# A change to a kernel

A Trainium2 kernel in raw Bass. Each change is traced through the code before it is run; then its result is given, and at the end why.

## The inputs

From the reference program:

~~~python
D_MODEL = 1024
BATCH = 1
SEQ = 256
DEPTH = 2
GRID_W = 64
CTX_LEN = 256
N_MIXERS = 2
HEAD_DIM = 64
NORM_EPS = 1e-6
ATTN_SCALE = HEAD_DIM ** -0.5
A_HEADS = 16
A_KV_HEADS = 4
A_GROUP = A_HEADS // A_KV_HEADS
A_WIDTH = A_HEADS * HEAD_DIM
A_KV_WIDTH = A_KV_HEADS * HEAD_DIM
A_IN = 2 * A_WIDTH + 2 * A_KV_WIDTH
ROPE_THETA = 10000.0
ROPE_AXIS_DIM = HEAD_DIM // 2
ROPE_HALF = ROPE_AXIS_DIM // 2
Q_BLOCK = 128
B_HEADS = 16
B_WIDTH = B_HEADS * HEAD_DIM
B_IN = 4 * B_WIDTH
WIN_R = 8
WIN_C = 16
N_A_LAYERS = (DEPTH + N_MIXERS - 1) // N_MIXERS
N_B_LAYERS = DEPTH // N_MIXERS
N_HEADS = 16
HEAD_DIM_2 = D_MODEL // N_HEADS
MOBA_BLOCK = 256
MOBA_TOPK = 3
N_BUCKETS = 32
MAX_DISTANCE = 128
D_FF = 2816
N_EXPERTS = 8
TOP_K = 2
D_FF_EXPERT = 3584
N_DENSE = (DEPTH + 1) // 2
N_MOE = DEPTH // 2
RMS_EPS = 1e-6
NEG_BIG = -1e30
_drawn_inputs = setup_inputs
def setup_inputs(seed=0):
    out = dict(first_inputs(seed))
    for name, value in second_inputs(seed + 1).items():
        if name != "x":
            out[name + "_2"] = value
    return out
def setup_inputs(seed=0):
    import zlib
    import numpy as np
    out = dict(_drawn_inputs(seed))
    spreads = {}
    factors = {'norm_g': 8.0,
     'a_q_norm_g': 4.456,
     'a_k_norm_g': 8.0,
     'b_rpb': 34.095,
     'final_norm_2': 7.937}
    for name, (base, spread) in spreads.items():
        noise = np.random.default_rng([zlib.crc32(name.encode()), seed]).standard_normal(out[name].shape)
        drawn = base * np.exp(spread * noise) if base else spread * noise
        out[name] = __import__('jax').numpy.asarray(drawn.astype(out[name].dtype))
    for name, factor in factors.items():
        out[name] = (out[name] * factor).astype(out[name].dtype)
    return out
~~~

## The kernel

This version passes the check below. Parts that the changes do not touch are left out, as marked.

~~~python
from contextlib import ExitStack
import numpy as np
import concourse.bass as bass
from concourse import mybir
ALU = mybir.AluOpType
ACT = mybir.ActivationFunctionType
AX = mybir.AxisListType
F32 = mybir.dt.float32
F32R = mybir.dt.float32r
I32 = mybir.dt.int32
U32 = mybir.dt.uint32
P = 128
D = 1024
CH = D // P
TOK = 256
TT = TOK // P
# ... lines 17 to 19 left out
GRID_W = 64
# ... lines 21 to 33 left out
TILE = 32
# ... lines 35 to 38 left out
SLOTS = WIDE * TILE
MORE = NARROW * TILE
# ... lines 41 to 52 left out
def shape_constants():
# ... lines 54 to 62 left out
    c0 = np.clip(col - 8, 0, GRID_W - 16)[:, None]
    kc = np.arange(GRID_W)[None, :]
    near = np.where((kc >= c0) & (kc < c0 + 16), 0.0, NEG)
# ... lines 66 to 85 left out
def build(nc, A, out):
# ... lines 87 to 94 left out
    def one_unit(name, w, cb, half):
        at.setdefault(name, len(units))
        unit_at[name, cb, half] = len(units)
        rows, cols = slice(half * 512, half * 512 + 512), slice(cb * 512, cb * 512 + 512)
# ... lines 99 to 128 left out
    def columns_by_half(name, w):
        at[name] = len(units)
        for half in range(2):
            for cb in range(2):
                unit_at[name, cb, half] = len(units)
                rows, cols = slice(half * 512, half * 512 + 512), slice(cb * 512, cb * 512 + 512)
# ... lines 135 to 210 left out
    def fill(st, j, part=None):
# ... lines 212 to 216 left out
        if part is None:
            return steps[first:first + sum(PIECES[j])]
        first += sum(PIECES[j][:part])
        return steps[first:first + PIECES[j][part]]
    def pairs_at(j, part=None):
        parts = OUT_PAIRS.get(j, ([], [], []))
        return parts[part] if part is not None else parts[0] + parts[1] + parts[2]
    def step_unit(name, pos, half):
        return unit_at[name, BLOCK_ORDER[name][pos] if name in BLOCK_ORDER else pos, half]
    def units_ready(st, i):
        name, out = filled[st]
        done = unit_at[name, QKV_ORDER[1], 1] + 1
        for j in range(i + 1):
            for _, pos, half, k in fill(st, j):
# ... lines 231 to 248 left out
    with top:
# ... lines 250 to 256 left out
        bank = [top.enter_context(nc.psum_tensor(f"bank{i}", [P, 512], F32)) for i in range(8)]
# ... lines 258 to 268 left out
        minus_half = sb("minus_half", [P, 8])
# ... lines 270 to 401 left out
        def hidden_chunks(p, j):
            q0, n = hidden_rows[CH * p + j]
            return [(q, q - PASSES[p][0] // P) for q in range(q0, q0 + n)]
        def turned_hidden(p, q, t):
            first, width = PASSES[p]
            g, k = divmod(q, width // P)
            c = WIDE * PASSES[0][1] * p + t * width + k * P + g * TILE
            return act_t[:, c:c + TILE]
# ... lines 410 to 413 left out
        def result_bank(t, last=False):
# ... lines 415 to 465 left out
        def attended(part, st, p):
            if st == "b":
                return (att_b_hi, att_b_lo)[part][:, p, 0:TOK]
            if st in filled:
                return (att_hi, att_lo)[part][:, p, :]
            ring = (h_hi, h_lo)[part]
            return ring[:, p % PAIRS, p // PAIRS * TOK:(p // PAIRS + 1) * TOK]
        def query_operand(st, h, q0):
            par = h % 2 * HD
            return {"a": q_a, "b": q_b}.get(st, q_2)[par:par + HD, h // 2, q0:q0 + P]
        def key_operand(st, h, k0, n):
            par = h % 2 * HD
            if st == "a":
                return k_a[par:par + HD, h // 4, k0:k0 + n]
            return (k_b if st == "b" else k_2)[par:par + HD, h // 2, k0:k0 + n]
# ... lines 481 to 484 left out
        norm_tiles = {"n0": 4, "n1": 4, "f1": 2, "n2": 2, "n3": 2, "n4": 2, "n5": 2, "n6": 2}
        whole = ("n0", "n1", "n2", "n3", "n4")
        rooted_late = ("n2", "n3", "n4")
        signals = {"squares": norm_tiles, "mean": {st: 1 for st in norm_tiles}, "root": {st: 1 for st in norm_tiles},
# ... lines 489 to 496 left out
        for role in ("scores", "prob", "prob_turned", "prob_t", "mixed"):
# ... lines 498 to 500 left out
        stage_sem = {role: sem(role) for role in signals}
# ... lines 502 to 504 left out
        S_BANK = {"a": [4, 5, 6, 3], "b": [4, 5], "s": [4, 5], "m": [4, 5]}
# ... lines 506 to 560 left out
        def _(sp):
# ... lines 562 to 584 left out
            def load_t5_bias():
                sp.wait_ge(sem("t5_rows_stored"), 16)
                for h in range(HEADS):
                    for t, c0, n, dst in t5_bias(h):
# ... lines 589 to 602 left out
            for n in range(NS):
                if n == 2:
                    for tokens, src in ((slice(0, TT), A["x"]), (slice(TT, 2 * TT), A["ctx"])):
# ... lines 606 to 649 left out
        def _(act):
# ... lines 651 to 700 left out
            def norm_squares(st, tiles, x_done):
                for t in range(tiles):
# ... lines 703 to 707 left out
            def norm(st, tiles, x_done, read_before, midway=None):
                if x_done:
                    norm_squares(st, tiles, x_done)
# ... lines 711 to 713 left out
                for c in range(CH):
                    if midway and c == CH // 2:
                        midway()
                    if l is not None and c % 2:
# ... lines 718 to 721 left out
                        for w in range(tiles // TT):
                            cols = slice(w * TOK, (w + 1) * TOK)
# ... lines 724 to 729 left out
                    nc.scalar.activation(h_hi[:, c, 0:tiles * P], work[:, c % 2, 0:tiles * P], ACT.Copy).then_inc(stage_sem["h_hi"], 1)
# ... lines 731 to 756 left out
            def attention_by_two(st):
                plan = plans[st]
                ends, n = group_ends(st), len(plan)
                for j in range(n // 2 + 6):
                    for i in (2 * j, 2 * j + 1):
                        if i >= n:
                            continue
                        s = bank[S_BANK[st][i % 4]]
# ... lines 765 to 767 left out
                        for g, (t, q0, k0, nk, c0) in enumerate(plan[i][1]):
                            last = nc.scalar.activation(prob_slot(i)[:, c0:c0 + nk], s[:, c0:c0 + nk], ACT.Exp,
# ... lines 770 to 783 left out
            def attention_b(evac):
                plan = plans["b"]
                for j in range(B_ROUNDS + 3):
# ... lines 787 to 789 left out
                    for u, i in ((2 * j - 2, 2 * j), (2 * j - 1, 2 * j + 1)):
                        if 0 <= u < len(plan):
# ... lines 792 to 795 left out
                        if i < len(plan):
# ... lines 797 to 799 left out
                            nc.scalar.activation(prob_slot(i), bank[S_BANK["b"][i % 2]][:], ACT.Exp, bias=negmax[:, i % 4, 0:1],
# ... lines 801 to 806 left out
            def attention_filled(st, evac):
                if st == "s":
                    nc.scalar.preload_act_table_set("natural_log_exp_and_others")
                def evacuate_part(j, part):
                    for name, pos, half, i in fill(st, j, part):
                        if half and QKV_ORDER[pos] >= 4:
                            evacuate(name, pos, i, evac)
                for j in range(PAIRS + 3):
                    units_now = (2 * j, 2 * j + 1) if j < PAIRS else ()
                    evacuate_part(j - 1, 2)
                    if st == "s":
                        for i in units_now:
                            act.wait_ge(*reached("s", "scores", i + 1))
                            nc.scalar.activation(softplus_slot(i), bank[S_BANK["s"][i % 2]][:, 0:T5W], ACT.Abs).then_inc(sem("s_abs"), 1)
# ... lines 821 to 826 left out
                    else:
                        for i in units_now:
# ... lines 829 to 831 left out
                            for g, (t, q0, k0, nk, c0) in enumerate(plans["m"][i][1]):
                                last = nc.scalar.activation(prob_slot(i)[:, c0:c0 + nk], bank[S_BANK["m"][i % 2]][:, c0:c0 + nk], ACT.Exp,
# ... lines 834 to 873 left out
            def turn_a(cb):
                mods("a_in", cb)
                if 1 <= cb <= 3:
                    for tt in range(4):
# ... lines 878 to 880 left out
                        cols = slice(tt * P, (tt + 1) * P)
# ... lines 882 to 943 left out
            def squares(st, tiles, x_done, scratch):
                for t in range(tiles):
# ... lines 946 to 954 left out
            act.wait_ge(*reached("n5", "root", 1))
# ... lines 956 to 1007 left out
            squares("n6", TT, lambda t: (sem("x_added"), 4 * t + 4), lambda t: xs[:, TT + t, :])
            act.wait_ge(sem("y_gained"), 1)
            act.wait_ge(*reached("n6", "root", 1))
            nc.scalar.activation(xs[:, TT, :], xs[:, 0, :], ACT.Copy, scale=stat[:, 8:9]).then_inc(sem("y_done"), 1)
        @block.vector
        def _(dve):
# ... lines 1014 to 1033 left out
            nc.vector.memset(minus_half[:], -0.5).then_inc(sem("cleared"), 1)
# ... lines 1035 to 1045 left out
                last = nc.vector.tensor_scalar(gate_sel[:, r, :], ones[:, 0:P], spread[:, r:r + 1], None, ALU.mult)
            last.then_inc(sem("gate_sel_ready"), 1)
            for w in range(2):
                for t in range(TT):
                    cos = work[:, 1, t * HD:(t + 1) * HD]
                    sin = work[:, 1, (TT + t) * HD:(TT + t + 1) * HD]
                    nc.vector.tensor_tensor(rope[:, 2 * w, t, :], cos, qk_g[:, w, :], ALU.mult)
                    g4 = qk_g[:, w, :].rearrange("p (a h i) -> p a h i", a=2, h=2)
                    s4 = sin.rearrange("p (a h i) -> p a h i", a=2, h=2)
                    o4 = rope[:, 2 * w + 1, t, :].rearrange("p (a h i) -> p a h i", a=2, h=2)
                    for half in range(2):
                        last = nc.vector.tensor_tensor(o4[:, :, half, :], s4[:, :, half, :], g4[:, :, 1 - half, :], ALU.mult)
            last.then_inc(sem("rope_ready"), 1)
            def add_mod_bias(q):
                l, blocks = MODS[q]
                dve.wait_ge(sem("mod_turned"), rows_turned.index(q) + 1)
                turned = mod_bank(q)[:, 0:16].rearrange("p (c s w) -> p s c w", s=2, w=2)
                for s, cb in enumerate(blocks):
                    b = vec_t[:, V_BMOD + 24 * l + 4 * cb:V_BMOD + 24 * l + 4 * cb + 4]
                    last = nc.vector.tensor_tensor(mod[:, l, 4 * cb:4 * cb + 4, :], turned[:, s],
                                                   b.unsqueeze(2).broadcast_to([P, 4, 2]), ALU.add)
                last.then_inc(sem("mod_ready"), 1)
            def gains(l, half):
                n = 2 * l + half + 1
                dve.wait_ge(sem("mod_ready"), n)
                c = slice(4 * half, 4 * half + 4)
                for w in range(2):
                    last = nc.vector.scalar_tensor_tensor(gain[:, l, c, w], mod[:, l, CH + 4 * half:CH + 4 * half + 4, w], 1.0,
                                                          vec_t[:, V_NORM + CH * l + 4 * half:V_NORM + CH * l + 4 * half + 4],
                                                          ALU.add, ALU.mult)
                last.then_inc(sem("gain_ready"), 1)
                dve.wait_ge(sem("gain_ready"), n)
            def roots(st, tiles):
                dve.wait_ge(*reached(st, "squares", tiles))
                v, r = stat[:, 4:4 + tiles], stat[:, 8:8 + tiles]
                nc.vector.tensor_scalar(v, stat[:, 0:tiles], 1.0 / D, EPS, ALU.mult, ALU.add).then_inc(stage_sem["mean"], 1)
                dve.wait_ge(*reached(st, "root", 1))
                return r
            def norm_diag(st, tiles):
                r = roots(st, tiles)
                for t in range(tiles):
                    nc.vector.tensor_scalar(diag[:, t, :], eye, r[:, t:t + 1], None, ALU.mult).then_inc(stage_sem["diag"], 1)
            def late_norm(st):
                for c in range(CH):
                    dve.wait_ge(*reached(st, "h_hi", c + 1))
                    nc.vector.scalar_tensor_tensor(h_lo[:, c, 0:TOK], late_turned(c), late_gain(st, c), h_hi[:, c, 0:TOK].bitcast(F32),
                                                   ALU.mult, ALU.subtract).then_inc(stage_sem["h_lo"], 1)
            def late_diag(st):
                for t in range(TT):
                    nc.vector.tensor_scalar(diag[:, t, :], eye, late_root(st)[:, t:t + 1], None, ALU.mult).then_inc(stage_sem["diag"], 1)
            def keep_root(st):
                dve.wait_ge(*reached(st, "root_spread", 1))
                nc.vector.tensor_copy(root_row, bank[4][:, 0:TOK]).then_inc(stage_sem["root_kept"], 1)
                dve.wait_ge(*reached(st, "root_kept", 1))
            def evacuate_qk(name, pos, i, flip):
                cb = QKV_ORDER[pos]
                g = group_at[name] + sum(blocks_of[name][:pos]) + i
                dve.wait_ge(product, g + 1)
                b, c = bank[g % 4][:, 0:TOK], cb % 2 * 4 + i
                by_tile = lambda ap: ap.rearrange("p (t n) -> p t n", t=TT)
                if cb >= 2:
                    ins = nc.vector.tensor_tensor(k_2[:, c, :], b, root_row, ALU.mult)
                else:
                    turn = (lambda ap: by_tile(ap)[:, :, ::-1]) if flip else by_tile
                    ins = nc.vector.scalar_tensor_tensor(by_tile(q_2[:, c, :]), turn(b), HD ** -0.5, turn(root_row), ALU.mult, ALU.mult)
                ins.then_inc(emptied["dve"], 1)
            def norm(st, tiles, scale, shift, read_before, midway=None, early=None):
                if st != "n0":
                    norm_diag(st, tiles)
                if read_before is not None:
                    wait_used(dve, read_before)
                width = tiles * P
# ... lines 1118 to 1124 left out
                for c in range(CH):
# ... lines 1126 to 1134 left out
                    for w in range(tiles // TT):
                        cols = slice(w * TOK, (w + 1) * TOK)
# ... lines 1137 to 1157 left out
            def attention_by_two(st, gate, read_before):
                plan = plans[st]
                ends, n = group_ends(st), len(plan)
                wait_used(dve, read_before)
                for j in range(n // 2 + 7):
                    for i in (2 * j, 2 * j + 1):
                        if i >= n:
                            continue
                        h, segs, _ = plan[i]
                        s = bank[S_BANK[st][i % 4]]
                        dve.wait_ge(*reached(st, "scores", i + 1))
                        if i >= 4:
                            dve.wait_ge(*reached(st, "exp", i - 3))
                        nc.vector.tensor_reduce(negmax[:, i % 4, 0:len(segs)], s[:].rearrange("p (g n) -> p g n", g=len(segs)), AX.X, ALU.max,
                                                negate=True).then_inc(stage_sem["negmax"], 1)
                    if 0 < j <= n // 2:
                        u = 2 * (j - 1)
                        segs = plan[u][1]
                        two = slice(u % 4, u % 4 + 2)
                        dve.wait_ge(*reached(st, "exp", u + 2))
                        then(nc.vector.reciprocal(inv[:, two, 0:len(segs)], total[:, two, 0:len(segs)]), "dve_step")
                        for i in (u, u + 1):
                            for g, (t, q0, k0, nk, c0) in enumerate(segs):
                                pr = prob_slot(i)[:, c0:c0 + nk]
# ... lines 1182 to 1198 left out
            def attention_b(gate):
                plan = plans["b"]
                for j in range(B_ROUNDS + 3):
                    if j < B_ROUNDS:
                        for i in (2 * j, 2 * j + 1):
                            h, segs, _ = plan[i]
                            s = bank[S_BANK["b"][i % 2]]
                            dve.wait_ge(*reached("b", "scores", i + 1))
                            dve.wait_ge(sem("b_bias_ready"), h + 1)
                            nc.vector.tensor_tensor(s[:, 0:TOK], s[:, 0:TOK], near_bias(h)[:, segs[0][0], :], ALU.add)\
# ... lines 1209 to 1214 left out
                        two = slice(u % 4, u % 4 + 2)
# ... lines 1216 to 1232 left out
            def attention_filled(st, gate):
                def evacuate_part(j, part):
                    for name, pos, half, i in fill(st, j, part):
                        if half and QKV_ORDER[pos] < 4:
                            evacuate_qk(name, pos, i, st == "m")
                for j in range(PAIRS + 3):
# ... lines 1239 to 1247 left out
                    if st == "s":
                        for i in units_now:
                            a, s = softplus_slot(i), bank[S_BANK["s"][i % 2]]
# ... lines 1251 to 1260 left out
                        for i in units_now:
                            o, s = weight_slot(i), bank[S_BANK["s"][i % 2]]
                            dve.wait_ge(sem("s_softplus"), i + 1)
                            nc.vector.tensor_tensor(o, s[:, 0:T5W], o, ALU.subtract).then_inc(sem("s_log_weight"), 1)
                    else:
                        for i in units_now:
                            h, segs, _ = plans["m"][i]
                            s = bank[S_BANK["m"][i % 2]]
                            dve.wait_ge(sem("t5_bias_landed"), 32 * HEADS)
                            dve.wait_ge(*reached("m", "scores", i + 1))
                            for t, c0, nk, b in t5_bias(h):
                                ins = nc.vector.tensor_tensor(s[:, c0:c0 + nk], s[:, c0:c0 + nk], b, ALU.add)
                            ins.then_inc(sem("m_bias_used"), 1)
                        for i in units_now:
                            s = bank[S_BANK["m"][i % 2]]
# ... lines 1276 to 1278 left out
                            for g, (t, q0, k0, nk, c0) in enumerate(plans["m"][i][1]):
                                last = nc.vector.tensor_reduce(negmax[:, i % 4, g:g + 1], s[:, c0:c0 + nk], AX.X, ALU.max, negate=True)
# ... lines 1281 to 1292 left out
                    if st == "m" and units_now:
                        u = 2 * j
                        two, segs = slice(u % 4, u % 4 + 2), plans["m"][u][1]
                        dve.wait_ge(*reached("m", "exp", u + 2))
                        then(nc.vector.reciprocal(inv[:, two, 0:len(segs)], total[:, two, 0:len(segs)]), "dve_step")
                        for i in units_now:
                            for g, (t, q0, k0, nk, c0) in enumerate(segs):
                                pr = prob_slot(i)[:, c0:c0 + nk]
# ... lines 1301 to 1305 left out
            def residual(name, st, tiles, gates):
                g0 = group_at[name]
                for cb in range(2):
                    split(at[name] + 4 if name in ("b_out", "o0", "o1") else beyond(unit_at[name, cb, 1], 1 if (name, cb) == ("a_out", 1) else 2))
                    cols = slice(cb * 512, (cb + 1) * 512)
                    for t in range(tiles):
                        g = g0 + cb * tiles + t
# ... lines 1313 to 1426 left out
            dve.wait_ge(*reached("n2", "root", 1))
# ... lines 1428 to 1537 left out
            dve.wait_ge(*reached("n5", "root", 1))
# ... lines 1539 to 1597 left out
            def visit(v, groups, last):
# ... lines 1599 to 1613 left out
                for t in range(TT):
                    dst = pick_g[:, t, 0:groups * P].rearrange("p (a b s) -> p a b s", a=groups, b=4)
                    src = slot_number[:, 0:groups * TILE].rearrange("p (a s) -> p a s", a=groups).unsqueeze(2)
                    ins = nc.vector.tensor_scalar(dst, src.broadcast_to([P, groups, 4, TILE]), now[:, t:t + 1], now[:, 4 + t:5 + t],
# ... lines 1618 to 1646 left out
            def gain_row(t):
                dve.wait_ge(*reached("n6", "squares", t + 1))
                nc.vector.tensor_tensor(xs[:, t, :], xs[:, t, :], gate_b[:, 1, :], ALU.mult).then_inc(sem("y_gained"), 1)
            gain_row(0)
            dve.wait_ge(*reached("n6", "squares", TT))
            nc.vector.tensor_scalar(stat[:, 4:4 + TT], stat[:, 0:TT], 1.0 / D, EPS, ALU.mult, ALU.add).then_inc(stage_sem["mean"], 1)
            gain_row(1)
            dve.wait_ge(*reached("n6", "root", 1))
# ... lines 1655 to 1657 left out
        def _(pool):
            def root(st, tiles):
                pool.wait_ge(*reached(st, "mean", 1))
                c = TT if st == "n2" else 0
                nc.gpsimd.tensor_tensor(stat[:, 8 + c:8 + c + tiles], stat[:, 4 + c:4 + c + tiles], minus_half[:, 0:tiles], ALU.pow)\
                  .then_inc(stage_sem["root"], 1)
            pool.wait_ge(sem("cleared"), 4)
            root("n0", 4)
            for j in range(12):
                heads = 8 if j < 8 else 4
                pool.wait_ge(sem("a_qk_mean"), j + 1)
                nc.gpsimd.tensor_tensor(qk_root[:, 0:heads], stat[:, 8:8 + heads], minus_half[:, 0:heads], ALU.pow)\
# ... lines 1670 to 1676 left out
            root("n1", 4)
# ... lines 1678 to 1683 left out
            root("f1", TT)
            root("n2", TT)
            root("n3", TT)
            root("n4", TT)
            pool.wait_ge(sem("f1_x_done"), 2)
            pool.dma_start(gate_b[:, 0, :], bass.AP(A["ffn_norm_2"].tensor, D, [[0, P], [1, D]])).then_inc(sem("ffn_gain_landed"), 16)
            pool.dma_start(gate_b[:, 1, :], bass.AP(A["final_norm_2"].tensor, 0, [[0, P], [1, D]])).then_inc(sem("last_gain_landed"), 16)
            pool.dma_start(route[:], A["route"]).then_inc(sem("route_landed"), 16)
            pool.dma_start(router_w[:], router.rearrange("(c p) e -> p c e", p=P)).then_inc(sem("route_landed"), 16)
            root("n5", TT)
            def step(ins):
                ins.then_inc(sem("pool_step"), 1)
                gate_steps[0] += 1
                pool.wait_ge(sem("pool_step"), gate_steps[0])
            gate_steps = [0]
            pool.wait_ge(sem("gap_exp"), 1)
            step(nc.gpsimd.memset(minus_one[:], -1.0))
            step(nc.gpsimd.tensor_scalar(gates[:, :, 2], gates[:, :, 1], 1.0, None, ALU.add))
            step(nc.gpsimd.tensor_tensor(gates[:, :, 2], gates[:, :, 2], minus_one[:, 0:TT], ALU.pow))
            step(nc.gpsimd.tensor_tensor(gates[:, :, 3], gates[:, :, 1], gates[:, :, 2], ALU.mult))
            pool.wait_ge(sem("pick_ready"), 1)
            gate_of = lambda c: gates[:, :, c].unsqueeze(2).broadcast_to([P, TT, EXP])
            step(nc.gpsimd.tensor_tensor(facts[:, 4:6, :], hot[:, :, 0, :], gate_of(2), ALU.mult))
            step(nc.gpsimd.tensor_tensor(hot_gate[:], hot[:, :, 1, :], gate_of(3), ALU.mult))
            nc.gpsimd.tensor_tensor(facts[:, 4:6, :], facts[:, 4:6, :], hot_gate[:], ALU.add).then_inc(sem("gates_ready"), 1)
            pool.wait_ge(sem("n5_h_ready"), 2 * TT)
            for t in range(TT):
                pool.dma_start(token_rows[t * P:(t + 1) * P, :], xs[:, TT + t, :]).then_inc(sem("token_rows_stored"), 16)
            pool.wait_ge(sem("token_rows_stored"), 16 * TT)
            def visit(v, groups):
                rows = groups * TILE
                pool.wait_ge(sem("slot_token_ready"), v + 1)
                pool.nop().then_inc(sem("pool_step"), 1)
                pool.indirect_dma_start(slot_row[0:rows, :], None, token_rows, bass.IndirectOffsetOnAxis(ap=slot_token[0:rows, 0:1], axis=0))\
                    .then_inc(sem("slot_row_landed"), 16)
            for v in range(len(FIRST_VISITS)):
                visit(v, (FIRST_VISITS + [NARROW])[v + 1])
            pool.wait_ge(sem("routed"), 1)
            last_visit = pool.value_load(ids[0:1, 15:16], min_val=EXP - 1, max_val=VISITS - 1)
            with pool.Fori(len(FIRST_VISITS), last_visit) as v:
                visit(v, NARROW)
            root("n6", TT)
        @block.tensor
        def _(pe):
            def three(out_, a_hi, a_lo, b_hi, b_lo, start, stop):
                nc.tensor.matmul(out_, a_hi, b_hi, start=start, stop=False)
                nc.tensor.matmul(out_, a_hi, b_lo, start=False, stop=False)
                return nc.tensor.matmul(out_, a_lo, b_hi, start=False, stop=stop)
            pe.wait_ge(sem("vectors_landed"), 112)
            pe.wait_ge(sem("constants_landed"), 32)
            nc.tensor.transpose(bank[6][:, 0:NVEC], work[0:NVEC, 0, 0:P], eye[0:NVEC, 0:NVEC]).then_inc(sem("vec_turned"), 1)
            pe.wait_ge(sem("t5_landed"), 32)
            nc.tensor.matmul(bank[7][0:HEADS, 0:T5W], work[0:BUCKETS, 3, 0:HEADS], work[0:BUCKETS, 2, 0:T5W],
                             start=True, stop=True).then_inc(sem("t5_rows"), 1)
            def mod_unit(q, s, half):
                l, blocks = MODS[q]
                m = unit_at[f"mod{l}", blocks[s], half]
                pe.wait_ge(*raw_landed(m))
                if q == 3 and s + half == 0:
                    pe.wait_ge(sem("mod_row_ready"), 3)
                if q == 4 and s + half == 0:
                    pe.wait_ge(sem("gate_ready"), 4)
                w = raw_unit(m).rearrange("p (c n) -> p c n", c=4)
                for c in range(4):
                    ins = nc.tensor.matmul(mod_bank(q)[32 * c:32 * c + 4, :], silu_c[:, 4 * half + c, s, :], w[:, c, :],
                                           start=s + half == 0, stop=s + half == 2)
                ins.then_inc(w_used, 1)
            def mod_units(q, *which):
                for s in which:
                    for half in range(2):
                        mod_unit(q, s, half)
            def turn_mod(q):
                pe.wait_ge(sem("mod_row_ready"), q + 1)
                for i in range(4):
                    ins = nc.tensor.matmul(mod_bank(q)[:, 4 * i:4 * i + 4], mod_row[:, i * P:(i + 1) * P], spread, start=True, stop=True)
                ins.then_inc(sem("mod_turned"), 1)
            pe.wait_ge(sem("silu_c_ready"), 2)
            pe.wait_ge(sem("cleared"), 2)
# ... lines 1762 to 1765 left out
            def norm_chunks(st, tiles, chunks):
                for c in chunks:
# ... lines 1768 to 1771 left out
                    for t in range(tiles):
# ... lines 1773 to 1775 left out
            def norm(st, tiles):
                pe.wait_ge(*reached(st, "diag", tiles))
                norm_chunks(st, tiles, range(CH))
# ... lines 1779 to 1801 left out
            def half_group(name, pos, half, i, form, first=None, by_chunk=None):
# ... lines 1803 to 1812 left out
                for c in range(4):
# ... lines 1814 to 1817 left out
                    if form[0] == "rows":
                        cols = slice(form[1] * P, (form[1] + 1) * P)
                        ins = three(b[:], h_hi[:, k, cols], h_lo[:, k, cols], hi[:, c, :], lo[:, c, :], first_, last_)
                    else:
                        cols = slice(form[1] * P, (form[1] + 1) * P)
# ... lines 1823 to 1825 left out
                    ins.then_inc(product, 1)
                elif i == blocks_of[name][pos] - 1:
                    ins.then_inc(w_used, 1)
            def linear(name, blocks, forms, after=None, st=None, between=None, begin=0):
                for cb in range(begin, blocks):
                    for half in range(2):
                        for i, f in enumerate(forms(cb)):
                            half_group(name, cb, half, i, f, reached(st, "h_lo", CH) if st and cb == 0 and half else None)
                            if between:
                                between(cb, half, i)
                    if after:
                        after(cb)
            def mods_done(name, cb):
                if (name, cb) in mods_after:
                    mod_units(*mods_after[name, cb])
            def qkv_form(pos, i):
                return ("rows", i) if pos in (2, 5) else ("cols", i, TOK)
            def out_pair(st, p, cb):
                name = filled[st][1]
                g0, half = group_at[name], p // 4
                if p + cb == 0:
                    for g in (g0 - 1, group_at[filled[st][0]] + sum(blocks_of[filled[st][0]][:5]) - 1):
                        pe.wait_ge(emptied[emptied_by(g)[0]], emptied_by(g)[1])
                m = unit_at[name, cb, half]
                if p % 4 == 0:
                    pe.wait_ge(lo_ready, splits_before(m + 1))
                pe.wait_ge(*reached(st, "out_lo", p + 1))
                hi, lo = unit_view(w_hi, m, 4), unit_view(w_lo, m, 4)
                for t in range(TT):
                    tok = slice(t * P, (t + 1) * P)
                    ins = three(bank[(g0 + cb * TT + t) % 4][:], attended(0, st, p)[:, tok], attended(1, st, p)[:, tok], hi[:, p % 4, :], lo[:, p % 4, :],
                                p == 0, p == PAIRS - 1)
                    if p == PAIRS - 1:
                        ins.then_inc(product, 1)
                if (p, cb) == (3, 1):
                    ins.then_inc(w_used, 1)
            def attention_by_two(st):
                plan = plans[st]
                starts, n = group_starts(st), len(plan)
                for j in range(n // 2 + 4):
                    if j < n // 2:
                        if j >= 2:
                            pe.wait_ge(*reached(st, "exp", 2 * j - 2))
                        for g in range(len(plan[2 * j][1])):
                            for i in (2 * j, 2 * j + 1):
                                h, segs, _ = plan[i]
                                t, q0, k0, nk, c0 = segs[g]
                                last = nc.tensor.matmul(bank[S_BANK[st][i % 4]][:, c0:c0 + nk], query_operand(st, h, q0),
                                                        key_operand(st, h, k0, nk), start=True, stop=True)
                                if g + 1 == len(segs):
                                    last.then_inc(stage_sem["scores"], 1)
                    for u in (2 * j - 4, 2 * j - 3):
                        if not 0 <= u < n:
                            continue
                        pe.wait_ge(*reached(st, "prob", u + 1))
                        if u >= 2:
                            pe.wait_ge(*reached(st, "prob_t", u - 1))
                        for k in range(4):
                            last = nc.tensor.transpose(bank[T_BANK[st][u % 2]][:, k * P:(k + 1) * P], prob_slot(u)[:, k * P:(k + 1) * P], eye)
                        last.then_inc(stage_sem["prob_turned"], 1)
                    v = 2 * j - 6
                    if 0 <= v < n:
                        p = plan[v][2]
                        if v in starts and p >= 2:
                            pe.wait_ge(*reached(st, "gated", p - 1))
                        pe.wait_ge(*reached(st, "prob_t", v + 2))
                        b = mixed_home(p)
                        pieces = [(t, k0 // P + k, c0 + k * P, k == 0, k == nk // P - 1)
                                  for t, q0, k0, nk, c0 in plan[v][1] for k in range(nk // P)]
                        for t, chunk, c, first, end in pieces:
                            for u in (v, v + 1):
                                par = u % 2 * HD
                                last = nc.tensor.matmul(b[par:par + HD, t * P:(t + 1) * P], value_operand(st, plan[u][0], chunk),
                                                        prob_t_slot(u)[:, c:c + P], start=first, stop=end)
                                if (t, chunk, c, first, end) == pieces[-1]:
                                    last.then_inc(stage_sem["mixed"], 1)
                pe.wait_ge(*reached(st, "out_lo", max(group_ends(st).values()) + 1))
            def attention_b():
                plan = plans["b"]
                values = group_at["b_in"] + sum(blocks_of["b_in"][:7])
                pe.wait_ge(emptied["act"], emptied_by(values - 1)[1])
                pe.wait_ge(sem("gate_ready"), 6)
                def turn(u):
                    pe.wait_ge(*reached("b", "prob", u + 1))
                    if u:
                        pe.wait_ge(*reached("b", "prob_t", u))
                    for k in range(4):
                        last = nc.tensor.transpose(bank[T_BANK["b"][0]][:, k * P:(k + 1) * P], prob_slot(u)[:, k * P:(k + 1) * P], eye)
                    last.then_inc(stage_sem["prob_turned"], 1)
                for j in range(B_ROUNDS + 3):
                    if j < B_ROUNDS:
                        if j:
                            pe.wait_ge(*reached("b", "exp", 2 * j))
                        for i in (2 * j, 2 * j + 1):
                            h, ((t, q0, k0, nk, c0),), _ = plan[i]
                            nc.tensor.matmul(bank[S_BANK["b"][i % 2]][:], query_operand("b", h, q0), key_operand("b", h, k0, nk),
                                             start=True, stop=True).then_inc(stage_sem["scores"], 1)
                    if 0 < j <= B_ROUNDS:
                        turn(2 * j - 2)
                    v = 2 * j - 4
                    if 0 <= v < len(plan):
                        p = plan[v][2]
                        if v % 4 == 0 and p:
                            pe.wait_ge(*reached("b", "gated", p))
                        if p == PAIRS // 2:
                            pe.wait_ge(emptied["act"], emptied_by(values + 3)[1])
                        pe.wait_ge(*reached("b", "prob_t", v + 2))
                        b = bank[O_BANK["b"][0]]
                        t, q0, k0, nk, c0 = plan[v][1][0]
                        for chunk in range(4):
                            for u in (v, v + 1):
                                par = u % 2 * HD
                                last = nc.tensor.matmul(b[par:par + HD, t * P:(t + 1) * P], value_operand("b", plan[u][0], k0 // P + chunk),
                                                        prob_t_slot(u)[:, chunk * P:(chunk + 1) * P], start=chunk == 0, stop=chunk == 3)
                                if chunk == 3:
                                    last.then_inc(stage_sem["mixed"], 1)
                    if 0 < j <= B_ROUNDS:
                        turn(2 * j - 1)
                    for half, i in B_VALUES.get(j, []):
                        half_group("b_in", 7, half, i, ("rows", i))
                    for p, cb in B_OUT.get(j, []):
                        out_pair("b", p, cb)
            def attention_filled(st):
                name = filled[st][0]
                g0 = group_at[name]
                def evacuated(blocks):
                    who, n = emptied_by(g0 + sum(blocks_of[name][:blocks]) - 1)
                    return emptied[who], n
                def pieces(j, part):
                    for piece in fill(st, j, part):
                        half_group(*piece, qkv_form(piece[1], piece[3]))
                    for p, cb in pairs_at(j, part):
                        out_pair(st, p, cb)
                def turn(u):
                    pe.wait_ge(*reached(st, "prob", u + 1))
                    if u:
                        pe.wait_ge(*reached(st, "prob_t", u))
                    source = weight_slot(u) if st == "s" else prob_slot(u)
                    for c in range(T5W // P):
                        last = nc.tensor.transpose(bank[T_BANK[st][0]][:, c * P:(c + 1) * P], source[:, c * P:(c + 1) * P], eye)
                    last.then_inc(stage_sem["prob_turned"], 1)
                def weighted_sums(p):
                    if p:
                        pe.wait_ge(*reached(st, "gated", p))
                    if p in (0, PAIRS // 2):
                        pe.wait_ge(*evacuated(3 if p == 0 else 6))
                    pe.wait_ge(*reached(st, "prob_t", 2 * p + 2))
                    b = bank[O_BANK[st][0]]
                    chunks = [(t, k0 // P + c, c0 + c * P, c == 0, c == nk // P - 1)
                              for t, q0, k0, nk, c0 in plans[st][2 * p][1] for c in range(nk // P)]
                    for n, (t, chunk, c0, first, end) in enumerate(chunks):
                        for u in (2 * p, 2 * p + 1):
                            par = u % 2 * HD
                            last = nc.tensor.matmul(b[par:par + HD, t * P:(t + 1) * P], value_operand(st, u, chunk),
                                                    prob_t_slot(u)[:, c0:c0 + P], start=first, stop=end)
                            if n + 1 == len(chunks):
                                last.then_inc(stage_sem["mixed"], 1)
                for j in range(PAIRS + 3):
                    if j in (0, PAIRS // 2):
                        pe.wait_ge(*evacuated(2 if j == 0 else 5))
                    if j < PAIRS:
                        if j:
                            pe.wait_ge(*((sem("s_log_weight"), 2 * j) if st == "s" else reached("m", "exp", 2 * j)))
                        segs = plans[st][2 * j][1]
                        for g, (t, q0, k0, nk, c0) in enumerate(segs):
                            for i in (2 * j, 2 * j + 1):
                                last = nc.tensor.matmul(bank[S_BANK[st][i % 2]][:, c0:c0 + nk], query_operand(st, i, q0),
                                                        key_operand(st, i, k0, nk), start=g == 0 or st == "m", stop=st == "m")
                                if st == "m" and g + 1 == len(segs):
                                    last.then_inc(stage_sem["scores"], 1)
                        if st == "s":
                            for i in (2 * j, 2 * j + 1):
                                last_keys = bank[S_BANK[st][i % 2]][:].rearrange("p (a n) -> p a n", a=2)[:, :, 0:P]
                                nc.tensor.matmul(last_keys, future[:, 0:P], future[:, P:2 * P].unsqueeze(1).broadcast_to([P, 2, P]),
                                                 start=False, stop=True).then_inc(stage_sem["scores"], 1)
                    if 0 <= j - 2 < PAIRS:
                        weighted_sums(j - 2)
                    pieces(j, 0)
                    if 0 < j <= PAIRS:
                        turn(2 * j - 2)
                    pieces(j, 1)
                    if 0 < j <= PAIRS:
                        turn(2 * j - 1)
                    pieces(j, 2)
            def spread_gates(w, n0):
                pe.wait_ge(sem("gate_sel_ready"), 1)
                for half in range(2):
                    nc.tensor.matmul(bank[4 + (n0 + half) % 4][:], gate_sel[:, 2 * half + w, :], gate_row[:],
                                     start=True, stop=True).then_inc(sem("gate_spread"), 1)
            rows = lambda n: [("rows", t) for t in range(n)]
            cols = lambda n: [("cols", i, n) for i in range(4)]
            pe.wait_ge(*reached("n0", "diag", 4))
            norm_chunks("n0", 4, range(CH - 1))
            for i in range(4):
                half_group("a_in", 0, 0, i, ("rows", i), None, "n0" if i == 0 else None)
                if i == 0:
                    mod_units(*mods_between["a_in", 0])
                if i == 1:
                    turn_mod(1)
            pe.wait_ge(sem("mod_ready"), 2)
            norm_chunks("n0", 4, [CH - 1])
            for i in range(4):
                half_group("a_in", 0, 1, i, ("rows", i), None, "n0" if i == 0 else None)
            def turn_a(cb):
                mods_done("a_in", cb)
# ... lines 2031 to 2074 left out
            def ff_out(j):
# ... lines 2076 to 2079 left out
                for half in range(2):
                    for t in range(TT):
                        for c in range(2):
                            tok = slice(c * TOK + t * P, c * TOK + (t + 1) * P)
                            n = slice(half * 512, (half + 1) * 512)
# ... lines 2085 to 2089 left out
            for j in range(HF):
                for kind in (1, 3):
# ... lines 2092 to 2097 left out
                    for i in range(2):
                        for c in range(CH):
                            if g == g0 and i == 0:
                                pe.wait_ge(*reached("n3", "h_lo", c + 1))
                            f = slice(i * P, (i + 1) * P)
# ... lines 2103 to 2114 left out
            for half in range(2):
                who, n = emptied_by(group_at["o1"] + TT * (half + 1) - 1)
                pe.wait_ge(emptied[who], n)
                for t in range(TT):
                    for c in range(4):
                        cols = slice((4 * half + c) * P, (4 * half + c + 1) * P)
# ... lines 2121 to 2148 left out
            def visit(v, groups, last):
# ... lines 2150 to 2176 left out
                def combine(before):
                    pe.wait_ge(sem("y_ready"), v)
                    for tok in range(TT):
                        for t in range(before):
                            for b in range(4):
                                part = slice(b * TILE, (b + 1) * TILE)
                                ins = nc.tensor.matmul(bank[COMBINE_BANKS[b]][:, tok * TOK:(tok + 1) * TOK],
                                                       pick_gt[part, t, tok * P:(tok + 1) * P], y_row[part, t, :],
                                                       start=tok == 0 and t == 0, stop=tok == TT - 1 and t == before - 1)
                    ins.then_inc(sem("y_combined"), 1)
                for n, (kind, p, c) in enumerate(visit_units):
# ... lines 2188 to 2215 left out
                    if kind == 2:
                        for i, (q, local) in enumerate(hidden_chunks(p, c)):
                            for t in range(groups):
                                for b in range(4):
                                    ins = nc.tensor.matmul(result_bank(t, last)[b * TILE:(b + 1) * TILE, :], turned_hidden(p, local, t),
                                                           w[:, i * D + b * TOK:i * D + (b + 1) * TOK],
                                                           start=q == 0 and (last or t % 2 == 0), stop=q == FE // P - 1 and (last or t in (1, 2)))
                    else:
                        width = PASSES[p][1]
                        for t in range(groups):
                            for g in range(4):
                                ins = nc.tensor.matmul(bank[t if kind == 1 else 3 + t][g * TILE:(g + 1) * TILE, 0:width],
                                                       xe[:, c, t * TILE:(t + 1) * TILE], w[:, g * width:(g + 1) * width],
# ... lines 2229 to 2234 left out
                for tok in range(TT):
                    for t in range(groups):
                        if tok == 0 and t:
                            pe.wait_ge(sem("last_y_ready_dve"), t)
                        for b in range(4):
                            part = slice(b * TILE, (b + 1) * TILE)
                            ins = nc.tensor.matmul(bank[4 * tok + b][:, 0:TOK], pick_gt[part, t, tok * P:(tok + 1) * P], y_row[part, t, :],
# ... lines 2242 to 2266 left out
~~~

## The check

Each version is built for the chip and then run in the instruction-level simulator with its race detector on. The run must end, and the outputs must be finite and agree with the reference within bounds. A version can fail by a data race, a semaphore race, a deadlock, NaN or inf, wrong values, a read of memory that it has not written, or a refusal by the build. The simulator fills memory that was never written with NaN and refuses most reads of bytes that still belong to an earlier tile.

## Change 1, to the kernel above

~~~diff
--- before.py
+++ after.py
@@ -1079,6 +1079,8 @@
                 dve.wait_ge(*reached(st, "squares", tiles))
                 v, r = stat[:, 4:4 + tiles], stat[:, 8:8 + tiles]
                 nc.vector.tensor_scalar(v, stat[:, 0:tiles], 1.0 / D, EPS, ALU.mult, ALU.add).then_inc(stage_sem["mean"], 1)
+                if st == "n6":
+                    nc.vector.tensor_tensor(r, v, minus_half[:, 0:tiles], ALU.pow).then_inc(stage_sem["root"], 1)
                 dve.wait_ge(*reached(st, "root", 1))
                 return r
             def norm_diag(st, tiles):
@@ -1722,7 +1724,6 @@
             last_visit = pool.value_load(ids[0:1, 15:16], min_val=EXP - 1, max_val=VISITS - 1)
             with pool.Fori(len(FIRST_VISITS), last_visit) as v:
                 visit(v, NARROW)
-            root("n6", TT)
         @block.tensor
         def _(pe):
             def three(out_, a_hi, a_lo, b_hi, b_lo, start, stop):
~~~

### Trace

1. Hunk 1, inside the VectorE helper `roots(st, tiles)`: after the `tensor_scalar` that increments `stage_sem["mean"]`, a branch `if st == "n6":` adds a `tensor_tensor(r, v, minus_half[:, 0:tiles], ALU.pow)` that increments `stage_sem["root"]`. It touches `stat[:, 4:...]`, `stat[:, 8:...]` and `minus_half`. Hunk 2, in the pool block: `root("n6", TT)` after the `Fori` goes away. It touches the same `stat` columns, `minus_half`, a wait on "mean" and one increment of "root".

2. What the removed line did. `def root(st, tiles)` on pool runs `pool.wait_ge(*reached(st, "mean", 1))`. For "n6" `c` is 0, since only "n2" gives `c = TT`. It then writes `stat[:, 8:10]` from `stat[:, 4:6]` to the power -0.5 and increments "root" once. So both the wait on "mean" and the increment leave the pool stream. Nothing else in the printed pool block follows that line, so no later pool instruction depended on them.

3. Who waits on the root of "n6"? ScalarE: `act.wait_ge(*reached("n6", "root", 1))`, followed by the Copy with `scale=stat[:, 8:9]` that increments "y_done". VectorE: `dve.wait_ge(*reached("n6", "root", 1))` after `gain_row(1)`. Both remain unchanged. Two engines need this increment.

4. What value do they wait for? `signals` holds `"root": {st: 1 for st in norm_tiles}`, and `norm_tiles` has eight stages: n0, n1, f1, n2, n3, n4, n5, n6. One increment is expected per stage. The body of `reached` is left out; with a running count "n6" would ask for 8, and with a semaphore per stage it would ask for 1. Either form needs one increment belonging to "n6".

5. Is the new branch ever traced with `st == "n6"`? The branch is a Python condition, so it emits an instruction only if `roots("n6", ...)` is called. The printed caller is `norm_diag`, through `r = roots(st, tiles)`, which `norm` calls when `st != "n0"`. The tail of the VectorE stream handles "n6" by hand: `gain_row(0)`, `dve.wait_ge(*reached("n6", "squares", TT))`, then `nc.vector.tensor_scalar(stat[:, 4:4 + TT], stat[:, 0:TT], 1.0 / D, EPS, ...)` with `.then_inc(stage_sem["mean"], 1)`, `gain_row(1)`, and `dve.wait_ge(*reached("n6", "root", 1))`. That code never enters `roots`.

6. Could an unseen call to `roots("n6", ...)` exist? "mean" is also declared with one increment per stage, and the inline `tensor_scalar` already supplies the one for "n6"; a call would supply a second. A call ahead of the inline code would also have to wait for the squares of "n6", which the inline code waits for itself. Lines 1655 to 1657 are left out, but they come after the VectorE wait on the root in the same in-order stream, so nothing there could satisfy it. The branch is dead code.

7. Count of "root" by hand. The pool calls printed are root("n0"), root("n1"), root("f1"), root("n2"), root("n3"), root("n4") and root("n5"): seven increments. The eighth was `root("n6", TT)`, now gone, with no replacement emitted. At the tail VectorE raises "mean" for "n6", finishes `gain_row(1)`, and stops at its root wait. ScalarE passes "squares" and `sem("y_gained")` at 1, then stops at its own root wait. "y_done" from ScalarE never rises. Pool has ended its stream. No remaining printed instruction raises "root".

8. Had the branch been reached, would it matter elsewhere? `v` is written by the preceding VectorE instruction with no wait between, and the Trainium skill's VectorE page says the DRAIN does not make a same-engine read-after-write safe. That would be a race on `stat[:, 4:6]`. Since the instruction is not emitted, the question does not arise. The operands are SBUF fp32 of equal shape, and the build has nothing new to judge.

9. Earlier stages are unaffected: for n1 to n5 the branch is false and pool still produces their roots, so nothing fails before the tail.

10. Weighing: the missing increment is certain on every schedule, whereas the race of step 8 exists only in code that is not traced. The forecast is that ScalarE and VectorE wait for ever on the root of "n6", and the run does not end.

Verdict before the run: it deadlocks (chance of passing: 3 in 100).

### Result

The version deadlocked.

~~~text
DeadlockException: Deadlock detected!
simulate(): machine quiescent with 6 timeline(s) still parked — deadlock:
  The program has branches, so an instruction said to be still to come may never run.
  Core 0: ACT is stuck at I-2661 (Activation, kernel.py:1011): root (Sem128) is 7 and must be >= 8. Everything found on this core that adds to it has run; PL I-5164 (TensorTensor, kernel.py:1664) is the last in program order.
  Core 0: DVE is stuck at I-5079 (EventSemaphore, just before kernel.py:1658): root (Sem128) is 7 and must be >= 8. Everything found on this core that adds to it has run; PL I-5164 (TensorTensor, kernel.py:1664) is the last in program order.
  Core 0: PE is stuck at I-17196 (EventSemaphore): barrier_Pool_Activation_PE_DVE_SP_release (Sem97) is 0 and must be >= 1. PL I-17203 (EventSemaphore) would add 4, but comes 1 instruction after I-17202, where PL is stuck.
  Core 0: PL is stuck at I-17202 (EventSemaphore): barrier_Pool_Activation_PE_DVE_SP_gather (Sem96) is 1 and must be >= 4. SP I-17199 (Drain, just after kernel.py:647) would add 1, but comes 3 instructions after I-830, where SP is stuck; 2 more instructions would add to it.
  Core 0: SP is stuck at I-830 (DMACopy, kernel.py:647): y_done (Sem160) is 0 and must be >= 2. ACT I-2661 (Activation, kernel.py:1011) would add 1, but ACT is stuck at it; 1 more instruction would add to it.
~~~

## Trying a fix

Step 7 found this fault. `root (Sem128)` stays at 7 of 8 for ACT and DVE, and `y_done (Sem160)` at 0 holds SP. The branch sits in `roots`, which the "n6" tail never calls; the eighth power belongs in that tail, behind a "mean" wait.

~~~diff
--- before.py
+++ after.py
@@ -1080,6 +1080,4 @@
                 v, r = stat[:, 4:4 + tiles], stat[:, 8:8 + tiles]
                 nc.vector.tensor_scalar(v, stat[:, 0:tiles], 1.0 / D, EPS, ALU.mult, ALU.add).then_inc(stage_sem["mean"], 1)
-                if st == "n6":
-                    nc.vector.tensor_tensor(r, v, minus_half[:, 0:tiles], ALU.pow).then_inc(stage_sem["root"], 1)
                 dve.wait_ge(*reached(st, "root", 1))
                 return r
@@ -1653,4 +1651,6 @@
             dve.wait_ge(*reached("n6", "squares", TT))
             nc.vector.tensor_scalar(stat[:, 4:4 + TT], stat[:, 0:TT], 1.0 / D, EPS, ALU.mult, ALU.add).then_inc(stage_sem["mean"], 1)
+            dve.wait_ge(*reached("n6", "mean", 1))
+            nc.vector.tensor_tensor(stat[:, 8:8 + TT], stat[:, 4:4 + TT], minus_half[:, 0:TT], ALU.pow).then_inc(stage_sem["root"], 1)
             gain_row(1)
             dve.wait_ge(*reached("n6", "root", 1))
~~~

VectorE now supplies the eighth "root" increment, after waiting for its own "mean", so the read of `stat[:, 4:6]` is ordered. It has already waited for the "n5" root, which orders the new increment after Pool's seven and `minus_half` after its memset. The existing root wait covers the later read of `stat[:, 8:10]`. The main remaining risk is whether the build and simulator accept `ALU.pow` in a VectorE `tensor_tensor`; that is judged likely, so a pass is expected. Chance of passing: 87 in 100.

The patched version was refused by the build.

~~~text
DOES NOT COMPILE: (TensorTensor: I-5077)Source Kernel "kernel:"File "kernel.py",line 1654 [INTERNAL_ERROR] [NCC_IBIR766] Instruction I-5077 (TensorTensor) cannot run on engine DVE: TensorTensor 'pow' is only supported on the Pool engine; it has no datapath on engine [DVE] and produces an out-of-bounds NEFF. This is an instruction-specific engine requirement. Please check if the opcode is allowed to run on this engine with this exact instruction configuration.
[cut]
~~~

### A second try, on top of the first

The first try's placement is untested, since the build refused the operation: `TensorTensor 'pow' is only supported on the Pool engine`, for I-5077 at line 1654, the added `nc.vector.tensor_tensor(..., ALU.pow)`. Change 1 brought that operation to VectorE, and its untraced branch hid the refusal. Every other printed `ALU.pow` is on Pool. The message is cut. A repair that keeps the root on VectorE needs other arithmetic. Reading the bits as an integer, `1597463007 - 0.5 * bits` gives an inverse square root within about 3.5 percent. Three steps `y * (1.5 - 0.5 * v * y * y)` shrink the error to about 0.2 percent, 5e-6, then fp32 rounding. Each result is read by the next instruction, so each needs a semaphore wait; the tenth instruction raises "root". Scratch is `stat[:, 6:8]`, which the four-tile norms used earlier.

~~~diff
--- before.py
+++ after.py
@@ -1652,5 +1652,18 @@
             nc.vector.tensor_scalar(stat[:, 4:4 + TT], stat[:, 0:TT], 1.0 / D, EPS, ALU.mult, ALU.add).then_inc(stage_sem["mean"], 1)
             dve.wait_ge(*reached("n6", "mean", 1))
-            nc.vector.tensor_tensor(stat[:, 8:8 + TT], stat[:, 4:4 + TT], minus_half[:, 0:TT], ALU.pow).then_inc(stage_sem["root"], 1)
+            root_v, root_t, root_y = stat[:, 4:4 + TT], stat[:, 6:6 + TT], stat[:, 8:8 + TT]
+            root_steps = [0]
+            def root_step(ins):
+                ins.then_inc(sem("n6_root_step"), 1)
+                root_steps[0] += 1
+                dve.wait_ge(sem("n6_root_step"), root_steps[0])
+            root_step(nc.vector.tensor_scalar(root_y.bitcast(I32), root_v.bitcast(I32), -0.5, 1597463007.0, ALU.mult, ALU.add))
+            for n in range(3):
+                root_step(nc.vector.tensor_tensor(root_t, root_y, root_y, ALU.mult))
+                root_step(nc.vector.scalar_tensor_tensor(root_t, root_t, -0.5, root_v, ALU.mult, ALU.mult))
+                ins = nc.vector.scalar_tensor_tensor(root_y, root_t, 1.5, root_y, ALU.add, ALU.mult)
+                if n < 2:
+                    root_step(ins)
+            ins.then_inc(stage_sem["root"], 1)
             gain_row(1)
             dve.wait_ge(*reached("n6", "root", 1))
~~~

No power is left on VectorE, and its `mult` and `add` forms are already used in this kernel. The seed relies on VectorE converting int32 to fp32 and back; rounding there is harmless to a seed. Nine waited instructions and one "root" increment keep the order and the total of 8. New risks are the int32 views, the late use of `stat[:, 6:8]`, and one more semaphore, since the body of `sem` is left out. They are moderate. Chance of passing: 80 in 100.

The patched version passed the check.

The run confirms that VectorE can raise the eighth "root" itself, through int32 views and three refinement steps, within the check's bounds; the patched version was not run on a chip. The patch cures the fault. It gives up `ALU.pow` for an approximation, and the overlap in which Pool took the root beside `gain_row(1)`, since all ten instructions precede that call. Whether three steps are needed was not tested.

## Why change 1 failed

A wait for a count passes only if the increments that run add up to that count, and a Python branch emits nothing for a stage with which its helper is never called. Before the change, Pool's own "mean" wait and increment served "n6". The build's message gives the second rule: `pow` in a TensorTensor belongs to Pool. A chip would hang on change 1 too, since the Trainium skill's page on debugging hangs names unsatisfiable semaphore waits as a cause (not run).

The trace in hindsight. The forecast was right. Steps 5 and 7 decided it, and both hold. The result settles two open points: step 4's unseen `reached` uses a running count, and step 6's unseen call does not exist, since the seven printed Pool calls make up the whole count. Step 8's missing wait lies in unemitted code and was not run by itself; the patched version waits on "mean" first. Step 8's remark that the build has nothing new to judge holds only while the branch stays unemitted: the first try emitted the same operation on VectorE and was refused.

To carry over. When a semaphore increment moves from one engine's stream into a helper behind a stage test, check that the helper is really called for that stage, and recount the increments against every wait that stays. Check too that the new engine supports the operation that carries the increment.
